# Start-up loading and splitting of the first two weight tiles, reorganised into column halves

A Trainium2 kernel in raw Bass, reviewed for correctness before it was run.

## The reference

~~~python
import jax, jax.numpy as jnp
from jax import lax
import numpy as np
D_MODEL = 1024
BATCH = 1
SEQ = 128
DEPTH = 2
DEC_BATCH = 1
DEC_SEQ = 512
PAST_LEN = 128
GRID_W = 64
D_SSM = 1024
HEAD_DIM_SSM = 64
N_HEADS_SSM = D_SSM // HEAD_DIM_SSM
N_GROUPS_SSM = 4
D_STATE = 128
D_CONV = 5
SSD_CHUNK = 128
CONV_DIM = D_SSM + 2 * N_GROUPS_SSM * D_STATE
D_GMLP = 1024
N_GROUPS_GMLP = 8
GMLP_GROUP_DIM = D_GMLP // N_GROUPS_GMLP
GMLP_CHUNK = 128
IN_SIZES = (CONV_DIM, D_SSM, 2 * N_HEADS_SSM, D_GMLP, D_GMLP, D_GMLP, D_MODEL, D_MODEL)
D_IN = CONV_DIM + D_SSM + 2 * N_HEADS_SSM + 3 * D_GMLP + 2 * D_MODEL
EPS = 1e-6
kernel_name = 'hybrid_ssd_gmlp_diffusion_step'
def _split_points(sizes):
    pts, acc = [], 0
    for s in sizes[:-1]:
        acc += s
        pts.append(acc)
    return pts
def rms_norm(x, w):
    xf = x.astype(jnp.float32)
    y = xf * lax.rsqrt(jnp.mean(xf * xf, axis=-1, keepdims=True) + EPS)
    return (y * w.astype(jnp.float32)).astype(x.dtype)
def layer_norm(x, w, b):
    xf = x.astype(jnp.float32)
    mu = jnp.mean(xf, axis=-1, keepdims=True)
    xc = xf - mu
    y = xc * lax.rsqrt(jnp.mean(xc * xc, axis=-1, keepdims=True) + EPS)
    return (y * w.astype(jnp.float32) + b.astype(jnp.float32)).astype(x.dtype)
def _dwconv(x, w, b):
    y = lax.conv_general_dilated(x, w[:, None, :], window_strides=(1,), padding='SAME',
                                 dimension_numbers=('NWC', 'WIO', 'NWC'),
                                 feature_group_count=x.shape[-1])
    return y + b
def _grid_to_col_major(t, rows):
    b, l = t.shape[:2]
    rest = t.shape[2:]
    return t.reshape((b, rows, GRID_W) + rest).swapaxes(1, 2).reshape((b, l) + rest)
def _col_major_to_grid(t, rows):
    b, l = t.shape[:2]
    rest = t.shape[2:]
    return t.reshape((b, GRID_W, rows) + rest).swapaxes(1, 2).reshape((b, l) + rest)
def _segsum(a):
    cs = jnp.cumsum(a, axis=-1)
    diff = cs[..., :, None] - cs[..., None, :]
    t = a.shape[-1]
    mask = jnp.tril(jnp.ones((t, t), dtype=bool))
    return jnp.where(mask, diff, -jnp.inf)
def _ssd_scan(x, dt, a, b_mat, c_mat, h0):
    bsz, l, h, p = x.shape
    n = b_mat.shape[-1]
    rep = h // b_mat.shape[2]
    nc = l // SSD_CHUNK
    bh = jnp.repeat(b_mat, rep, axis=2).reshape(bsz, nc, SSD_CHUNK, h, n)
    chh = jnp.repeat(c_mat, rep, axis=2).reshape(bsz, nc, SSD_CHUNK, h, n)
    xc = (x * dt[..., None]).reshape(bsz, nc, SSD_CHUNK, h, p)
    a_dt = (dt * a).reshape(bsz, nc, SSD_CHUNK, h).transpose(0, 3, 1, 2)
    a_cum = jnp.cumsum(a_dt, axis=-1)
    lmat = jnp.exp(_segsum(a_dt))
    y_diag = jnp.einsum('bclhn,bcshn,bhcls,bcshp->bclhp', chh, bh, lmat, xc)
    decay_states = jnp.exp(a_cum[..., -1:] - a_cum)
    states = jnp.einsum('bcshn,bhcs,bcshp->bchpn', bh, decay_states, xc)
    states = jnp.concatenate([h0[:, None], states], axis=1)
    chunk_decay = jnp.exp(_segsum(jnp.pad(a_cum[..., -1], ((0, 0), (0, 0), (1, 0)))))
    new_states = jnp.einsum('bhzc,bchpn->bzhpn', chunk_decay, states)
    states_in, final = new_states[:, :-1], new_states[:, -1]
    y_off = jnp.einsum('bclhn,bchpn,bhcl->bclhp', chh, states_in, jnp.exp(a_cum))
    return (y_diag + y_off).reshape(bsz, l, h, p), final
def _ssd_branch(xbc_raw, dt_raw, z, h0, conv_w, conv_b, dt_bias, a_log, d_skip, ssm_norm_w, rows):
    col_major = rows is not None
    if col_major:
        xbc_raw = _grid_to_col_major(xbc_raw, rows)
        dt_raw = _grid_to_col_major(dt_raw, rows)
    xbc = jax.nn.silu(_dwconv(xbc_raw, conv_w, conv_b))
    bsz, l, _ = xbc.shape
    xs, bm, cm = jnp.split(xbc, [D_SSM, D_SSM + N_GROUPS_SSM * D_STATE], axis=-1)
    f32 = jnp.float32
    xs = xs.reshape(bsz, l, N_HEADS_SSM, HEAD_DIM_SSM).astype(f32)
    bm = bm.reshape(bsz, l, N_GROUPS_SSM, D_STATE).astype(f32)
    cm = cm.reshape(bsz, l, N_GROUPS_SSM, D_STATE).astype(f32)
    dt = jax.nn.softplus(dt_raw.astype(f32).reshape(bsz, l, 2, N_HEADS_SSM) + dt_bias.astype(f32))
    a = -jnp.exp(a_log.astype(f32))
    h0 = h0.astype(f32)
    y_f, h_f = _ssd_scan(xs, dt[:, :, 0], a[0], bm, cm, h0[:, 0])
    y_b, h_b = _ssd_scan(jnp.flip(xs, 1), jnp.flip(dt[:, :, 1], 1), a[1],
                         jnp.flip(bm, 1), jnp.flip(cm, 1), h0[:, 1])
    y = y_f + jnp.flip(y_b, 1) + d_skip.astype(f32)[:, None] * xs
    y = y.reshape(bsz, l, D_SSM).astype(z.dtype)
    if col_major:
        y = _col_major_to_grid(y, rows)
    y = rms_norm(y * jax.nn.silu(z), ssm_norm_w)
    return y, jnp.stack([h_f, h_b], axis=1)
def _gmlp_branch(u_raw, v_raw, z, ln_w, ln_b, w_sp, b_sp):
    u = jax.nn.gelu(u_raw)
    v = layer_norm(jax.nn.gelu(v_raw), ln_w, ln_b)
    bsz, l, _ = v.shape
    vg = v.reshape(bsz, l // GMLP_CHUNK, GMLP_CHUNK, N_GROUPS_GMLP, GMLP_GROUP_DIM)
    s = jnp.einsum('gts,bnsgc->bntgc', w_sp, vg) + b_sp.T[None, None, :, :, None]
    return u * s.reshape(bsz, l, D_GMLP) * jax.nn.silu(z)
def _layer(x, mod, h0, lw, rows):
    (w_in, norm_w, conv_w, conv_b, dt_bias, a_log, d_skip, ssm_norm_w, w_out_m,
     sgu_ln_w, sgu_ln_b, w_sp, b_sp, w_out_g, w_out) = lw
    shift, scale, gate = jnp.split(mod, 3, axis=-1)
    h = rms_norm(x, norm_w) * (1 + scale[:, None]) + shift[:, None]
    proj = h @ w_in
    xbc_raw, z_m, dt_raw, u_raw, v_raw, z_g, gl_m, gl_g = jnp.split(
        proj, _split_points(IN_SIZES), axis=-1)
    y_m, h_fin = _ssd_branch(xbc_raw, dt_raw, z_m, h0, conv_w, conv_b, dt_bias, a_log,
                             d_skip, ssm_norm_w, rows)
    y_g = _gmlp_branch(u_raw, v_raw, z_g, sgu_ln_w, sgu_ln_b, w_sp, b_sp)
    merged = jax.nn.sigmoid(gl_m) * (y_m @ w_out_m) + jax.nn.sigmoid(gl_g) * (y_g @ w_out_g)
    return x + gate[:, None] * (merged @ w_out), h_fin
def setup_inputs(seed: int = 0) -> dict:
    key = jax.random.key(seed)
    ks = jax.random.split(key, 24)
    nrm = jax.random.normal
    f32 = jnp.float32
    dt_lo = CONV_DIM + D_SSM
    dt_hi = dt_lo + 2 * N_HEADS_SSM
    w_in = nrm(ks[5], (DEPTH, D_MODEL, D_IN), f32) * D_MODEL ** -0.5
    w_in = w_in.at[:, :, dt_lo:dt_hi].multiply(0.1)
    dt_init = jnp.exp(jax.random.uniform(ks[8], (DEPTH, 2, N_HEADS_SSM), f32,
                                         np.log(1e-3), np.log(1e-1)))
    dt_bias = dt_init + jnp.log(-jnp.expm1(-dt_init))
    return {
        'x_prompt': nrm(ks[0], (BATCH, SEQ, D_MODEL), f32),
        'x_sample': nrm(ks[1], (DEC_BATCH, DEC_SEQ, D_MODEL), f32),
        'state_ssm': 0.5 * nrm(ks[2], (DEC_BATCH, DEPTH, 2, N_HEADS_SSM, HEAD_DIM_SSM, D_STATE), f32),
        'c': nrm(ks[3], (DEC_BATCH, D_MODEL), f32),
        'c_ctx': nrm(ks[4], (D_MODEL,), f32),
        'w_ada': nrm(ks[6], (DEPTH, D_MODEL, 3 * D_MODEL), f32) * 0.5 * D_MODEL ** -0.5,
        'b_ada': 0.01 * nrm(ks[7], (DEPTH, 3 * D_MODEL), f32),
        'norm_w': 1.0 + 0.1 * nrm(ks[9], (DEPTH, D_MODEL), f32),
        'w_in': w_in,
        'conv_w': nrm(ks[10], (DEPTH, D_CONV, CONV_DIM), f32) * D_CONV ** -0.5,
        'conv_b': 0.01 * nrm(ks[11], (DEPTH, CONV_DIM), f32),
        'dt_bias': dt_bias,
        'a_log': jnp.log(jax.random.uniform(ks[12], (DEPTH, 2, N_HEADS_SSM), f32, 1.0, 16.0)),
        'd_skip': 1.0 + 0.1 * nrm(ks[13], (DEPTH, N_HEADS_SSM), f32),
        'ssm_norm_w': 1.0 + 0.1 * nrm(ks[14], (DEPTH, D_SSM), f32),
        'w_out_m': nrm(ks[15], (DEPTH, D_SSM, D_MODEL), f32) * D_SSM ** -0.5,
        'sgu_ln_w': 1.0 + 0.1 * nrm(ks[16], (DEPTH, D_GMLP), f32),
        'sgu_ln_b': 0.1 * nrm(ks[17], (DEPTH, D_GMLP), f32),
        'w_sp': nrm(ks[18], (DEPTH, N_GROUPS_GMLP, GMLP_CHUNK, GMLP_CHUNK), f32) * GMLP_CHUNK ** -0.5,
        'b_sp': 1.0 + 0.1 * nrm(ks[19], (DEPTH, N_GROUPS_GMLP, GMLP_CHUNK), f32),
        'w_out_g': nrm(ks[20], (DEPTH, D_GMLP, D_MODEL), f32) * D_GMLP ** -0.5,
        'w_out': nrm(ks[21], (DEPTH, D_MODEL, D_MODEL), f32) * D_MODEL ** -0.5,
        'final_norm_w': 1.0 + 0.1 * nrm(ks[22], (D_MODEL,), f32),
    }
def reference(x_prompt, x_sample, state_ssm, c, c_ctx, w_ada, b_ada, norm_w, w_in, conv_w,
              conv_b, dt_bias, a_log, d_skip, ssm_norm_w, w_out_m, sgu_ln_w, sgu_ln_b,
              w_sp, b_sp, w_out_g, w_out, final_norm_w):
    rows = x_sample.shape[1] // GRID_W
    h_ctx = x_prompt
    h_lat = x_sample
    h0_ctx = jnp.zeros((x_prompt.shape[0], 2, N_HEADS_SSM, HEAD_DIM_SSM, D_STATE), jnp.float32)
    silu_c = jax.nn.silu(c)
    silu_cctx = jax.nn.silu(c_ctx)[None, :]
    ctx_states = []
    for i in range(DEPTH):
        lw = (w_in[i], norm_w[i], conv_w[i], conv_b[i], dt_bias[i], a_log[i], d_skip[i],
              ssm_norm_w[i], w_out_m[i], sgu_ln_w[i], sgu_ln_b[i], w_sp[i], b_sp[i],
              w_out_g[i], w_out[i])
        mod_ctx = silu_cctx @ w_ada[i] + b_ada[i]
        mod_lat = silu_c @ w_ada[i] + b_ada[i]
        h_ctx, st = _layer(h_ctx, mod_ctx, h0_ctx, lw, None)
        ctx_states.append(st.astype(x_prompt.dtype))
        h_lat, _ = _layer(h_lat, mod_lat, state_ssm[:, i], lw, rows if i % 2 == 1 else None)
    new_state_ssm = jnp.stack(ctx_states, axis=1)
    y_prompt = rms_norm(h_ctx, final_norm_w)
    y_sample = rms_norm(h_lat, final_norm_w)
    return (y_prompt, y_sample, new_state_ssm)
_drawn_inputs = setup_inputs
def setup_inputs(seed=0):
    import zlib
    import numpy as np
    out = dict(_drawn_inputs(seed))
    spreads = {}
    factors = {'conv_b': 2.886,
     'd_skip': 12.576,
     'sgu_ln_w': 5.518,
     'sgu_ln_b': 4.897,
     'b_sp': 5.325,
     'ssm_norm_w': 2.768}
    for name, (base, spread) in spreads.items():
        noise = np.random.default_rng([zlib.crc32(name.encode()), seed]).standard_normal(out[name].shape)
        drawn = base * np.exp(spread * noise) if base else spread * noise
        out[name] = __import__('jax').numpy.asarray(drawn.astype(out[name].dtype))
    for name, factor in factors.items():
        out[name] = (out[name] * factor).astype(out[name].dtype)
    return out
~~~

## The kernel before

This version passed the check below.

Parts that the change does not touch are left out, as marked.

~~~python
from contextlib import ExitStack
import concourse.bass as bass
from concourse import mybir
P = 128
DEPTH, DM = 2, 1024
KC = DM // P
CTX, LAT = 128, 512
TOK = CTX + LAT
HALF = TOK // 2
GW, GH = 64, LAT // 64
NCH = TOK // P
NH, HD, NG = 16, 64, 4
HPG = NH // NG
GC = HPG * HD
TAPS = 5
PAD = TAPS // 2
CW = CTX + PAD + LAT
LAT0 = CTX + PAD
RAW = CW + 2 * PAD
PITCH = (RAW + 7) // 8 * 8
NCONV = 16
EPS = 1e-6
NT = NCONV + 8 + 16 + 8 + 32 + 8
N_TILES = 1 + NT
LAST = ((0, 3), (3, 5))
LAST_KS = (((0, 1), (1, 3), (3, 5), (5, 6), (6, 8)), ((0, 1), (1, 3), (3, 5), (5, 7), (7, 8)))
V_AT = (3, 4, 6, 7, 13, 15, 17, 19)
VT = 4
VKS = KC // VT
CONV_AT = tuple(p for p in range(24) if p not in V_AT)
T_UZ, T_G, T_ZM, T_M, T_OUT = 24, 40, 56, 64, 80
GLM_AT = (T_M, T_M + 1) + tuple(T_M + 2 * j for j in range(2, 8))
OM_AT = (T_M + 2, T_M + 3) + tuple(T_M + 2 * j + 1 for j in range(2, 8))
RAWT = NRAW = 3
DTG = 4
WQ = 4
KS = [k + KC // 2 * half for k in range(KC // 2) for half in (0, 1)]
# ... lines 38 to 59 left out
ACC_USES = accumulator_uses()
def weight_at(p):
    if p in CONV_AT:
        return 1 + CONV_AT.index(p)
# ... lines 64 to 67 left out
    if p >= T_M:
        return 51 + 4 * GLM_AT.index(p) if p in GLM_AT else 52 + 4 * OM_AT.index(p)
    if p >= T_ZM:
        return 41 + p - T_ZM
    return 49 + 4 * ((p - T_G) // 2) + (p - T_G) % 2
F32 = mybir.dt.float32
F32R = mybir.dt.float32r
ALU = mybir.AluOpType
ACT = mybir.ActivationFunctionType
AXX = mybir.AxisListType.X
A_UNITS = [(c, g) for g in range(NG) for c in range(NCH)]
B_UNITS = [(c, g) for c in range(NCH) for g in range(NG)]
NU = len(A_UNITS)
A_AT = [(20 + a, 2) for a in range(5)] + [(25 + a // 3, 2 + 3 * (a % 3)) for a in range(16)]
CUMS_AT = V_AT[VT - 1] + 1
XS_AT = {p + 1: j for j, p in enumerate(CONV_AT[8:])}
XG_AT = {p + 5: j for j, p in enumerate(CONV_AT[8:])}
XG_LAST = max(XG_AT)
BS_AT = ({1: (0,), 2: (1,), 5: (2,), 7: (3,)}, {2: (0, 1), 5: (2,), 7: (3,)})
BG_AT = {8: (0, 1), 10: (2,), 11: (3,)}
BS_ROW = (6, 7, 5, 6)
READY_AT = {3: (("b", 0), ("b", 1)), 4: (("b", 2), ("b", 3)), 9: (("x", 0),), 10: (("x", 1), ("a", 0), ("a", 1)), 11: (("x", 2),), 12: (("x", 3), ("a", 2)),
            13: (("a", 3),), 14: (("x", 4), ("a", 4)), 15: (("a", 5), ("x", 5), ("a", 6))}
V_BANK = (3, 2)
BN_AT = [8 * 25 + at for at in (3, 7, 10, 12, 15)]
PBB_AT = (27, 8)
SP_AT = [(29, 4), (30, 4), (31, 4), (33, 4), (35, 4), (37, 4), (38, 6), (39, 6)]
B_AT = [divmod(8 * T_G + 6 * b, 8) for b in range(NU + 2)]
B_AT = [(T_G - 2, 4), (T_G - 1, 8)] + [(p, k + 1) for p, k in B_AT[2:]]
STANDS = sorted([(at, "a", n) for n, at in enumerate(A_AT) if n > 0]
                + [(PBB_AT, "pbb", 0)]
                + [(at, "sp", n) for n, at in enumerate(SP_AT)] + [(at, "b", n) for n, at in enumerate(B_AT)])
def stands(p):
    return [(at[1], what, n) for at, what, n in STANDS if at[0] == p]
JOBS_FIRST = [(0, q, h) for h in (0, 1) for q in (1, 0)]
NF = len(JOBS_FIRST)
JOBS_LATER = [(0, 2, 0), (0, 2, 1)] + [(1, q, h) for q in (1, 0, 2) for h in (0, 1)]
ADA_AT = [[T_ZM + 3, T_ZM + 5, T_ZM + 7] + [T_M + n for n in range(17)] + [T_OUT + n + 1 for n in range(4)],
          [T_M + n + 1 for n in range(8)]]
ADA_BASE = (0, 24)
JOB_AT = [{T_M + 2: 1, T_M + 6: 2, T_M + 10: 3, T_M + 14: 4, T_OUT + 1: 5, T_OUT + 5: 6}, {T_M + 6: 7, T_M + 10: 8}]
SUMS_AT = {T_OUT: 5, T_OUT + 4: 6}
def ada_step(L, p):
    return ADA_BASE[L] + ADA_AT[L].index(p + 1) if p + 1 in ADA_AT[L] else None
def order_act():
    out = [(8 * (T_UZ + n + 1), "uz", n) for n in range(16)] + [(8 * (T_G + 2 * j + 1), "glg", j) for j in range(8)]
    out += [(8 * p + k + 0.5, what, n) for (p, k), what, n in STANDS if p > T_UZ and what in ("a", "b")]
    out += [(8 * 25 + 4, "store", 7), (8 * 27 + 4, "root", 0), (8 * 27 + 1, "wsphi", 0)] + [(8 * p + k + 5, "yghi", j) for j, (p, k) in enumerate(SP_AT)]
    return [(what, n) for at, what, n in sorted(out)]
def order_dve():
    out = [(8 * (T_UZ + n + 1) + 1, "uz", n) for n in range(1, 16, 2)]
    out += [(8 * (T_G + 2 * j + 2) + 1, "og", j) for j in range(8)]
    out += [(8 * p + k - 1.5, "a", n) for n, (p, k) in enumerate(A_AT) if 7 <= n < NU]
    out += [(at, "bn", c) for c, at in enumerate(BN_AT)] + [(8 * 26 + 7.5, "var", 0), (8 * 27 + 5, "rv", 0),
                                                                             (8 * 28 + 1.5, "pbb", 0), (8 * 27 + 4, "wsplo", 0)]
    out += [(8 * 26 + 1, "turn", 6), (8 * 27 + 1, "turn", 7)]
    out += [(8 * 27 + 6 + 3 * c, "ln", c) for c in range(NCH)] + [(8 * (31 + i) + 1.5, "scan", i) for i in range(6)]
    for j, (p, k) in enumerate(SP_AT):
        out += [(8 * p + k + 4, "sp", j), (8 * p + k + 7, "yglo", j)]
    out += [(8 * p + k, "b", n) for n, (p, k) in enumerate(B_AT)]
    return [(what, n) for at, what, n in sorted(out)]
class Chain:
    def __init__(self, eng, sem):
        self.eng, self.sem, self.n = eng, sem, 0
    def mark(self, ins):
        ins.then_inc(self.sem, 1)
        self.n += 1
        return self.n
    def wait(self, n=None):
        self.eng.wait_ge(self.sem, self.n if n is None else n)
    def link(self, ins):
        self.mark(ins)
        self.wait()
def build(nc, xT, wts, wada, cT, bada, normw, finalw, ssmw, convw, dtb, alog, dskip, lnw, lnb,
          wsp, bsp, h0, yT, st_out, x_mid, cum_dram):
    ctx = ExitStack()
    mga_dram = nc.dram_tensor("mga_dram", (P, KC, TOK), F32, kind="Internal").ap()
    xs_dram = nc.dram_tensor("xs_dram", (KC, NCH, P, P), F32, kind="Internal").ap()
    bs_dram = nc.dram_tensor("bs_dram", (NG, NCH, P, P), F32, kind="Internal").ap()
    xf_dram = nc.dram_tensor("xf_dram", (P, KC, TOK), F32, kind="Internal").ap()
    ex_dram = nc.dram_tensor("ex_dram", (DEPTH, NG, 2, HPG, TOK), F32, kind="Internal").ap()
# ... lines 149 to 161 left out
    ACTB = KC * TOK * 4
# ... lines 163 to 165 left out
    h_pre = place("h_pre", [P, KC, TOK], r_hl)
    w_st = new("w_st", [P, 2, KC * P])
    w_hi = new("w_hi", [P, 2, KC * P], F32R)
    w_lo = new("w_lo", [P, 2, KC * P], F32R)
    r_v = region(ACTB)
    v_tok = place("v_tok", [P, KC, NCH, P], r_v)
# ... lines 172 to 264 left out
    acc = [ctx.enter_context(nc.psum_tensor(f"acc{i}", [P, 2, 512], F32)) for i in range(2)]
    X = [ctx.enter_context(nc.psum_tensor(f"X{i}", [P, 512], F32)) for i in range(4)]
    def sem(name):
        return ctx.enter_context(nc.semaphore(name))
    w_landed = [sem("w_landed0"), sem("w_landed1")]
    w_split, tile_done, w_go = sem("w_split"), sem("tile_done"), sem("w_go")
    acc_free = [sem("acc_free0"), sem("acc_free1")]
    consts_in, consts_made, x_in = sem("consts_in"), sem("consts_made"), sem("x_in")
# ... lines 273 to 313 left out
    mga_out = [sem("mga_out0"), sem("mga_out1")]
    s_act, s_dve, s_pool = sem("s_act"), sem("s_dve"), sem("s_pool")
    def ada_first(n):
        return ada_pre[:, n, :, :] if n < 4 * NF - 1 else ada_st[:, 0, :, :]
    def job_rows(n):
        return acc[n][:, 0, :] if n < 2 else X[2][:, :]
    DT_FIRST = (X[3][:, 0:HALF], X[1][:, 0:HALF], X[1][:, HALF:HALF + 2])
    def dt_sums(L):
        a = acc_of(("dt", L)) if L > 0 else None
        return (a[:, 0, 0:HALF], a[:, 1, 0:HALF], a[:, 1, HALF:HALF + 2]) if L > 0 else DT_FIRST
    def acc_of(t):
        return acc[ACC_USES[t][0]]
    def f(ap):
        return ap.bitcast(F32)
    def chunk_off(c):
        return 0 if c == 0 else LAT0 + P * (c - 1)
    def xcols(pair, c):
        return pair[1][:, 0:P] if c == 0 else pair[0][:, P * (c - 1):P * c]
    def sq_base(n):
        return (KC - 1) * n
    def evacuated(eng, t):
        eng.wait_ge(acc_free[ACC_USES[t][0]], ACC_USES[t][1] + 1)
    def raw_buf(p):
        return c_buf[2 if p in ("dt", 2) else 3]
    def halves(buf):
        return buf[:, 0:TOK].rearrange("p (b n) -> p b n", b=2)
    def store_y(eng, n):
        part, (k0, k1) = [(part, ks) for part in range(len(LAST)) for ks in LAST_KS[part]][n]
        rows = slice(P * LAST[part][0], P * LAST[part][1])
        eng.dma_start(yT[:, k0:k1, rows], xr[:, k0:k1, rows]).then_inc(out_done, 16)
    block = ctx.enter_context(nc.Block())
    @block.sync
    def _(sp):
        def weight(t, slot):
            L, p = divmod(t, NT)
            at = L * (N_TILES) + weight_at(p)
            dst, src = w_st[:, slot, :], wts[at, :, :]
            if p in V_AT:
                n, part = VKS * P, V_AT.index(p) % VT
                dst = dst.rearrange("p (t n) -> p t n", t=VT)
                src = wts[at - part:at - part + VT, :, n * part:n * (part + 1)].rearrange("t p n -> p t n")
            sp.dma_start(dst, src).then_inc(w_landed[slot], 16)
        def ada(n):
            if n >= 2:
                sp.wait_ge(ada_used, n - 1)
            L, q, hf = JOBS_LATER[n // 4]
            sp.dma_start(ada_st[:, n % 2, :, :], wada[L, q, hf, n % 4, :, :, :]).then_inc(ada_in[n % 2], 16)
        def dt_weight(L):
            sp.dma_start(dtw[:, :, :], wts[L * (N_TILES), :, :].rearrange("p (k n) -> p k n", n=P)[:, :, 0:32])\
                .then_inc(dtw_in, 16)
        def b_gather(L, g):
            sp.wait_ge(tile_done, L * NT + RAWT)
            if g == 3:
                sp.wait_ge(bt_ready, NG * L + 1)
            sp.wait_ge(bs_stored[g], 32 * (L + 1))
            src = bs_dram[g, :, :, :].rearrange("c (b f) (q t) -> q f (c b) t", f=32, t=32)
            for q in range(4):
                sp.dma_start(bs[g][32 * q:32 * (q + 1), :, :, :].rearrange("p c b t -> p (c b) t"), src[q])\
                    .then_inc(bs_in[g], 16)
        def x_gather(L, j):
            if j >= 2:
                sp.wait_ge(xt_done, 8 * L + j - 1)
            else:
                sp.wait_ge(bt_ready, NG * (L + 1))
            sp.wait_ge(xs_stored[j % 2], 32 * (KC // 2 * L + j // 2 + 1))
            src = xs_dram[j, :, :, :].rearrange("c (b f) (q t) -> q f (c b) t", f=32, t=32)
            for q in range(4):
                sp.dma_start(xs[j % 2][32 * q:32 * (q + 1), :, :, :].rearrange("p c b t -> p (c b) t"), src[q])\
                    .then_inc(xs_in[j % 2], 16)
            sp.dma_start(xf_dram[:, j, 0:CTX], xo[:, j % 2, 0:CTX]).then_inc(xf_stored[j % 2], 16)
            sp.dma_start(xf_dram[:, j, CTX:TOK], xo[:, j % 2, LAT0:LAT0 + LAT]).then_inc(xf_stored[j % 2], 16)
        def load_consts():
            for dst, src in ((convw_sb, convw), (dtb_sb, dtb), (finalw_sb, finalw), (ssmw_sb, ssmw),
                             (dskip_sb, dskip), (lnw_sb, lnw)):
                dst = dst[0:32] if dst is dtb_sb else dst[:]
                sp.dma_start(dst, src).then_inc(consts_in, 16)
        sp.dma_start(c_sb[:, :, :], cT).then_inc(c_in, 16)
        sp.dma_start(xr[:, 0:KC // 2, :], xT[:, 0:KC // 2, :]).then_inc(x_half, 16)
        sp.dma_start(xr[:, KC // 2:KC, :], xT[:, KC // 2:KC, :]).then_inc(x_in, 16)
        sp.dma_start(bada_sb[:, :, :], bada).then_inc(norm_in, 16)
        sp.dma_start(normw_sb[:, :, :], normw).then_inc(norm_in, 16)
        sp.dma_start(ea[:, :], alog).then_inc(norm_in, 16)
        for n in range(4 * NF):
            L, q, hf = JOBS_FIRST[n // 4]
            sp.dma_start(ada_first(n), wada[L, q, hf, n % 4, :, :, :]).then_inc(pre_in[n // 2], 16)
            if n == 7:
                dt_weight(0)
                weight(0, 0)
            if n == 11:
                weight(1, 1)
        load_consts()
        for t in range(2, DEPTH * NT):
            L, p = divmod(t, NT)
            sp.wait_ge(w_split, WQ * (t - 1))
            weight(t, t % 2)
            for g in BG_AT.get(p, ()):
                b_gather(L, g)
            if p in XG_AT:
                x_gather(L, XG_AT[p])
            if p == XG_LAST + 1:
                for half in xf_stored:
                    sp.wait_ge(half, 32 * KC // 2 * (L + 1))
                sp.dma_start(wsp_sb[:, :, :], wsp[L, :, :, :]).then_inc(wsp_in, 16)
                sp.dma_start(pbb[:, :, :].rearrange("p g n -> p (g n)"), bsp[L:L + 1, :].partition_broadcast(P))\
                    .then_inc(wsp_in, 16)
            j = (p - T_G - 5) // 2
            if 0 <= j < KC and p == T_G + 2 * j + 5:
                evacuated(sp, L * NT + T_G + 2 * j + 1)
                sp.dma_start(mga_dram[:, j, :], c_buf[(1, 4)[j % 2]][:, :]).then_inc(mga_out[j % 2], 16)
            if p == T_ZM + 1:
                sp.wait_ge(tile_done, L * NT + T_ZM)
                for half in xf_stored:
                    sp.wait_ge(half, 32 * KC // 2 * (L + 1))
                for i, k in enumerate((slice(0, KC // 2), slice(KC // 2, KC))):
                    sp.dma_start(xf[:, k, :], xf_dram[:, k, :]).then_inc(xf_in[i], 16)
            if p == T_ZM + 5:
                sp.wait_ge(tile_done, L * NT + T_ZM)
                for half in mga_out:
                    sp.wait_ge(half, 16 * KC // 2 * (L + 1))
                sp.dma_start(mga[:, :, :], mga_dram).then_inc(mga_in, 16)
            if L < DEPTH - 1 and p == T_OUT + 3:
                evacuated(sp, L * NT + OM_AT[KC - 1])
                dt_weight(L + 1)
# ... lines 437 to 446 left out
        sp.wait_ge(x_stored, 16)
    @block.gpsimd
    def _(pool):
        own = Chain(pool, s_pool)
        nc.gpsimd.memset(tri[:, :, :], 1.0)
        nc.gpsimd.memset(maskb[:, :], 1.0)
        nc.gpsimd.memset(ident[:, :], 0.0)
        nc.gpsimd.memset(ones[:, :], 1.0)
        own.link(nc.gpsimd.memset(eps_sb[:, :], EPS))
        for d in range(2):
            nc.gpsimd.affine_select(out=tri[:, d, :], in_=tri[:, d, :], compare_op=ALU.is_ge, fill=0.0,
                                    base=-d, pattern=[[1, P]], channel_multiplier=-1)
        nc.gpsimd.affine_select(out=maskb[:, :], in_=maskb[:, :], compare_op=ALU.is_ge, fill=0.0,
                                base=0, pattern=[[-1, P]], channel_multiplier=1)
        nc.gpsimd.affine_select(out=ident[:, :], in_=ident[:, :], compare_op=ALU.not_equal, fill=1.0,
                                base=0, pattern=[[-1, P]], channel_multiplier=1).then_inc(consts_made, 1)
        def quarter(w, slot, q):
            return w[:, slot, :].rearrange("p (b q n) -> p q b n", b=2, n=P)[:, q, :, :]
        def split(slot, landed, done):
            pool.wait_ge(w_landed[slot], landed)
            if done is not None:
                pool.wait_ge(tile_done, done)
                pool.sem_inc(w_go, 1)
        def split_hi(slot, q):
            nc.gpsimd.tensor_copy(quarter(w_hi, slot, q), quarter(w_st, slot, q)).then_inc(s_pool, 1)
        def split_lo(slot, q, n):
            pool.wait_ge(s_pool, n)
            nc.gpsimd.tensor_tensor(quarter(w_lo, slot, q), quarter(w_st, slot, q), f(quarter(w_hi, slot, q)),
                                    ALU.subtract).then_inc(w_split, 1)
        base = own.n
        for slot in range(2):
            split(slot, 16, None)
            split_hi(slot, 0)
            for q in range(WQ):
                if q + 1 < WQ:
                    split_hi(slot, q + 1)
                split_lo(slot, q, base + WQ * slot + q + 1)
        with pool.Fori(1, DEPTH * NT // 2) as i:
            for slot in range(2):
                split(slot, 16 * i + 16, 2 * i + slot - 1)
                split_hi(slot, 0)
                for q in range(WQ):
                    if q + 1 < WQ:
                        split_hi(slot, q + 1)
                    split_lo(slot, q, 2 * WQ * i + (base + WQ * slot + q + 1))
    @block.tensor
    def _(pe):
        mm = nc.tensor.matmul
        def acc_ready(t):
            at, n = ACC_USES[t]
            if n > 0:
                pe.wait_ge(acc_free[at], n)
        def v_tile(t, part, ready=None, hooks=()):
            j, L = V_AT.index(t % NT) // VT, t // NT
            a, s = acc_of(t), t % 2
            outs = ((2, X[0][:, :]), (3, X[1][:, :]), (4, X[V_BANK[j]][:, :]), (0, a[:, 0, :]), (1, a[:, 1, :]))
            if part == 0:
                if j > 0:
                    pe.wait_ge(v_made, 2 * L + j)
                if ready is not None:
                    pe.wait_ge(hpre_ready, 8 * (ready[2] + 1))
            step = 0
            for i in range(VKS):
                k = VKS * part + i
                pe.wait_ge(w_split, WQ * t + 3 + i)
                if ready is not None:
                    for r in ready[0:2]:
                        pe.wait_ge(r, 8 * ready[2] + k + 1)
                for c, out in outs:
                    if k == 0 and c == 4:
                        if j == 0 and L == 0:
                            pe.wait_ge(dtu_ready, 1)
                        if j > 0:
                            pe.wait_ge(cum_ready, L + 1)
                    if k == 0 and c == 0:
                        acc_ready(t)
                    for n, (w, x) in enumerate(((w_hi, h_hi), (w_lo, h_hi), (w_hi, h_lo))):
                        last = mm(out.rearrange("p (t n) -> p t n", t=VT), x[:, k, P * c:P * (c + 1)],
                                  w[:, s, :].rearrange("p (t k n) -> p k t n", t=VT, n=P)[:, i, :, :],
                                  start=(k == 0 and n == 0), stop=(k == KC - 1 and n == 2))
                    step += 1
                    if step == VKS * NCH:
                        last.then_inc(tile_done, 1)
                    for at, hook in hooks:
                        if step == -(-at * VKS * NCH // KC):
                            hook()
        def tile(t, hi, lo, ready=None, hooks=(), more=0, ks=KS):
            acc_ready(t)
            for n, k in enumerate(ks):
                last = chunk(t, k, hi, lo, ready, more)
                if n == KC - 1:
                    last.then_inc(tile_done, 1)
                for at, hook in hooks:
                    if at == n + 1:
                        hook()
        def split_in(t, k):
            pe.wait_ge(w_split, WQ * t + k % WQ + 1)
        def chunk(t, k, hi, lo, ready=None, more=0):
            a, s, cols = acc_of(t), t % 2, slice(k * P, (k + 1) * P)
            split_in(t, k)
            for n, (w, x) in enumerate(((w_hi, hi), (w_lo, hi), (w_hi, lo))):
                if ready is not None and n != 1:
                    pe.wait_ge(ready[n // 2], 8 * ready[2] + k + 1)
                for hf in range(2):
                    n1 = HALF + hf * more
                    last = mm(a[:, hf, 0:n1], w[:, s, cols], x[:, k, hf * HALF:hf * HALF + n1],
                              start=(k == 0 and n == 0), stop=(k == KC - 1 and n == 2))
            return last
        def dt_part(L, half):
            sums = dt_sums(L)
            if half == 0 and L > 0:
                acc_ready(("dt", L))
            pe.wait_ge(dts_ready, 2 * L + half + 1)
            for hf, at, n, v in ((0, 0, CTX, 0), (0, CTX, HALF - CTX, 1), (1, 0, HALF, 1)):
                for j in range(DTG):
                    k = DTG * half + j
                    mm(sums[hf][32 * j:32 * j + 32, at:at + n], dts[:, k, v, :], xr[:, k, hf * HALF + at:hf * HALF + at + n],
                       start=(half == 0 and at == 0), stop=(half == 1 and hf == 0 and at > 0))
        def dt_shift(L):
            sums = dt_sums(L)
            for k in range(KC):
                j = k % DTG
                last = mm(sums[2][32 * j:32 * j + 32, :], dtw[:, k, :], mods[:, 3 * L, :, k],
                          start=False, stop=(k >= DTG))
            last.then_inc(dt_done, 1)
        def opening(hi, lo):
# ... lines 573 to 636 left out
        def last_tiles(t, hi, lo):
            for part, (c0, c1) in enumerate(LAST):
                rows = slice(P * c0, P * c1)
                for j in range(2):
# ... lines 641 to 643 left out
                    for at, k in enumerate(KS):
                        if part == 0:
                            split_in(t + j, k)
                        cols = slice(k * P, (k + 1) * P)
                        for n, (w, x) in enumerate(((w_hi, hi), (w_lo, hi), (w_hi, lo))):
                            last = mm(a[:, part, 0:P * (c1 - c0)], w[:, s, cols], x[:, k, rows],
                                      start=(k == 0 and n == 0), stop=(k == KC - 1 and n == 2))
# ... lines 651 to 723 left out
        def b_burst(L, b):
            base = NU * L
            if b >= 4:
                pe.wait_ge(y_out, base + b - 3)
            if b >= 2:
                u = b - 2
# ... lines 730 to 741 left out
            if b < NU:
# ... lines 743 to 746 left out
                else:
                    pe.wait_ge(gm_ready, base + b)
                last = mm(X[2][:, 0:P], bc[:, g, off:off + P], bc[:, 4 + g, off:off + P], start=True, stop=True)
            if b >= 3 and b % 2 == 1:
                pe.wait_ge(m_ready, base + b - 1)
                for s, u in enumerate((b - 3, b - 2)):
                    c, g = B_UNITS[u]
# ... lines 754 to 793 left out
        for L in range(DEPTH):
# ... lines 795 to 804 left out
            else:
                pe.wait_ge(sh_ready, 2 * L)
                tile(T0, p_hi, p_lo, ready=(phi_ready, plo_ready, L - 1), more=2,
                     hooks=[(4, lambda: stat_mm(2 * L)), (6, lambda: stat_bc(2 * L))])
                for half in range(2):
                    dt_part(L, half)
                dt_shift(L)
            for p in range(1 if L > 0 else 2, T_G):
# ... lines 813 to 816 left out
                rows, more = ((p_hi, p_lo), 2) if raw_rows else (h, 0)
                ready = (hhi_ready, h_ready, L) if L > 0 and RAWT <= p < RAWT + 3 else None
                if p in V_AT:
                    v_tile(T0 + p, V_AT.index(p) % VT, hooks=hooks, ready=ready)
# ... lines 821 to 824 left out
            for j in range(8):
                p = T_G + 2 * j
                tile(T0 + p, *h, hooks=within(p))
                tile(T0 + p + 1, yg_hi, yg_lo, ready=(yghi_ready, yg_ready, L) if j == 0 else None,
                     hooks=within(p + 1))
            for j in range(8):
                tile(T0 + T_ZM + j, *h, hooks=within(T_ZM + j))
            for p in range(T_M, T_OUT):
                if p in GLM_AT:
                    tile(T0 + p, *h, hooks=[(5, lambda: stat_mm(2 * L + 1))] if p == GLM_AT[1] else [])
                else:
                    tile(T0 + p, ym_hi, ym_lo, ready=(ymhi_ready, ym_ready, L) if p == OM_AT[0] else None,
                         hooks=[(3, lambda: stat_bc(2 * L + 1))] if p == OM_AT[0] else [])
                if p in JOB_AT[L]:
                    job_mm(JOB_AT[L][p])
            for j in range(8):
                if L == DEPTH - 1 and j >= 6:
                    if j == 6:
                        last_tiles(T0 + T_OUT + j, mh_hi, mh_lo)
                    continue
                tile(T0 + T_OUT + j, mh_hi, mh_lo, ready=(mhi_ready, mh_ready, L) if j == 0 else None,
                     ks=range(KC) if j == 0 else KS,
                     hooks=[(4, lambda: job_mm(JOB_AT[L][T_OUT + 5]))] if j == 6 and L == 0 else [])
# ... lines 848 to 850 left out
    def _(act):
        own = Chain(act, s_act)
        A = nc.scalar.activation
# ... lines 854 to 1205 left out
    def _(dve):
        own = Chain(dve, s_dve)
        TT, STT, TS = nc.vector.tensor_tensor, nc.vector.scalar_tensor_tensor, nc.vector.tensor_scalar
# ... lines 1209 to 1212 left out
        def ada(n):
# ... lines 1214 to 1220 left out
            for kk in range(2):
                k = 2 * part + kk
                for v in range(2):
                    o, w, s = ada_acc[job % 2][:, v, :], src[:, kk, :], sc[:, 1, k, v:v + 1]
                    ins = TS(o, w, s, None, ALU.mult) if k == 0 else \
                        STT(out=o, in0=w, scalar=s, in1=o, op0=ALU.mult, op1=ALU.add)
                    if kk == 1 and v == 1:
# ... lines 1228 to 1276 left out
        own.link(STT(out=sc[:, 1, :, :], in0=sc[:, 0, :, :], scalar=1.0, in1=c_sb[:, :, :], op0=ALU.add, op1=ALU.mult))
        own.link(TS(sc[:, 1, :, :], sc[:, 1, :, :], 0.5, None, ALU.mult))
        nc.vector.tensor_copy(scp[:, :, 0:2], sc[:, 1, :, :]).then_inc(sc_ready, 1)
        for k in range(KC):
# ... lines 1281 to 1289 left out
        for L in range(DEPTH):
# ... lines 1291 to 1294 left out
            SEG = ((0, slice(0, CTX), X[1][:, 0:CTX]), (1, slice(CTX, TOK), X[0][:, 0:LAT]))
            if L == 0:
                SEG = ((0, slice(0, CTX), c_buf[4][:, 0:CTX]), SEG[1])
            def h_low(k):
                dve.wait_ge(hhi_ready, 8 * L + k + 1)
                for v, cols, r in SEG:
                    last = STT(out=h_lo[:, k, cols], in0=h_pre[:, k, cols], scalar=mods[:, 3 * L, v, k:k + 1],
                               in1=f(h_hi[:, k, cols]), op0=ALU.add, op1=ALU.subtract)
                last.then_inc(h_ready, 1)
            def before(k):
# ... lines 1305 to 1308 left out
            def unscaled(p):
# ... lines 1310 to 1315 left out
                if p == "dt":
                    TS(bsh[:, RAWT, :], cols, dtb_sb[:, L:L + 1], None, ALU.add)
                else:
                    nc.vector.tensor_copy(bsh[:, p, :], cols)
# ... lines 1320 to 1324 left out
            if L == 0:
                dve.wait_ge(rbc_ready, 1)
                dve.wait_ge(rs_ready, 1)
                for half in range(2):
                    k0 = KC // 2 * half
                    if half == 1:
                        dve.wait_ge(ea_ready, 1)
                        for d in range(DEPTH):
                            TS(hrows[0:32, 2 + d, :], ident[0:32, 0:32], ea[:, d:d + 1], None, ALU.mult)
                        job_out(2)
                    before(k0)
                    before(k0 + 1)
                    dt_scaled(0, k0, k0 + KC // 2)
                    before(k0 + 2)
                    if half == 1:
                        before(k0 + 3)
                    job_out(2 * half + 1)
                    if half == 0:
                        before(k0 + 3)
                    for k in range(k0, k0 + KC // 2):
                        h_low(k)
                dve.wait_ge(consts_in, 16 * 6)
                own.link(TS(convw_sb[:, :, :, :], convw_sb[:, :, :, :], 0.5, None, ALU.mult))
                dve.wait_ge(dtrow_ready, 1)
                for v in range(2):
                    last = TS(hrows[:, v, :], sel[:, :], bsh[:, RAWT, v:v + 1], None, ALU.mult)
                last.then_inc(hrows_ready, 1)
            else:
# ... lines 1353 to 1380 left out
            def dt_plus():
                dve.wait_ge(dte_ready, L + 1)
                TS(u, e, 1.0, None, ALU.add).then_inc(dtu_ready, 1)
                dve.wait_ge(dtu_ready, L + 1)
                STT(out=e, in0=u, scalar=1.0, in1=e, op0=ALU.subtract, op1=ALU.subtract)
            def dt_finish():
                dve.wait_ge(dtl_ready, L + 1)
                own.link(nc.vector.reciprocal(u, u))
                own.link(TT(e, e, u, ALU.mult))
                own.link(TT(lu, lu, e, ALU.subtract))
                own.link(STT(out=tm[:, :, 0:32], in0=dtv, scalar=0.0, in1=lu, op0=ALU.max, op1=ALU.add))
                STT(out=tm[:, :, 32:64], in0=tm[:, :, 0:32], scalar=-1.0,
                    in1=ea_bc[:, L, :].unsqueeze(1).broadcast_to([P, NCH, 32]), op0=ALU.mult, op1=ALU.mult)\
                    .then_inc(tm_ready, 1)
            def decay_args():
# ... lines 1396 to 1398 left out
                tot = X[3][:, 160:320].rearrange("p (c d h) -> p d c h", d=2, h=NH)
                TS(ncf[:, :, :], cf, -1.0, None, ALU.mult)
                nc.vector.tensor_copy(ebs[:, :, :], eb)
                nc.vector.tensor_copy(ex[:, 1, :, :], eb)
# ... lines 1403 to 1405 left out
            def cum_rows():
                for at, sign in ((0, 1.0), (32, -1.0), (64, 1.0)):
                    rows = slice(at, at + NH)
                    TS(cum_t[rows, P:TOK], X[2][rows, :], sign, None, ALU.mult)
                    last = TS(cum_t[rows, 0:P], X[3][rows, 320:320 + P], sign, None, ALU.mult)
                last.then_inc(cum_ready, 1)
            def state_weights():
# ... lines 1413 to 1567 left out
            for what, n in order_dve():
# ... lines 1569 to 1588 left out
                elif what == "wsplo":
                    dve.wait_ge(wsphi_ready, L + 1)
                    TT(wsp_lo[:, :, :], wsp_sb[:, :, :], f(wsp_hi[:, :, :]), ALU.subtract).then_inc(wsplo_ready, 1)
                elif what == "rv":
                    dve.wait_ge(vroot, L + 1)
                    own.link(nc.vector.reciprocal(rv[:, :, :], rv[:, :, :]))
                elif what == "ln":
                    TS(v_tok[:, :, n, :], v_tok[:, :, n, :], mv[:, n, 0:1], rv[:, n, 0:1], ALU.subtract, ALU.mult)\
                        .then_inc(ln_ready, 1)
                elif what == "scan":
# ... lines 1599 to 1611 left out
                elif what == "yglo":
                    dve.wait_ge(yghi_ready, 8 * L + n + 1)
                    TT(yg_lo[:, n, :], c_buf[4][:, :], f(yg_hi[:, n, :]), ALU.subtract).then_inc(yg_ready, 1)
                elif what == "og":
                    t = T0 + T_G + 2 * n + 1
# ... lines 1617 to 1626 left out
            def later(p):
                n = ada_step(L, p)
                if n is not None:
                    ada(4 + n)
            dcol = lnb_sb
# ... lines 1632 to 1642 left out
            for j in range(8):
# ... lines 1644 to 1669 left out
                STT(out=ym_lo[:, j, :], in0=c_buf[1][:, :], scalar=ssmw_sb[:, L, j:j + 1], in1=f(ym_hi[:, j, :]),
                    op0=ALU.mult, op1=ALU.subtract).then_inc(ym_ready, 1)
                later(T_ZM + j)
            def merge_lo(k):
                dve.wait_ge(mhi_ready, 8 * L + k + 1)
                TT(mh_lo[:, k, :], mg[:, k, :], f(mh_hi[:, k, :]), ALU.subtract).then_inc(mh_ready, 1)
            rstd(2 * L + 1)
            for j in range(8):
# ... lines 1678 to 1700 left out
            for j in range(8):
# ... lines 1702 to 1718 left out
                if L < DEPTH - 1:
                    dve.wait_ge(phi_ready, 8 * L + j + 1)
                    for v, cols in ((0, slice(0, CTX)), (1, slice(CTX, TOK))):
                        last = STT(out=p_lo[:, j, cols], in0=xr[:, j, cols], scalar=amul[:, L + 1, v, j:j + 1],
                                   in1=f(p_hi[:, j, cols]), op0=ALU.mult, op1=ALU.subtract)
                    last.then_inc(plo_ready, 1)
                    if j == 6:
                        dve.wait_ge(sh_ready, 2 * L + 1)
                        TT(p_lo[:, :, TOK:TOK + 2], mods[:, 3 * (L + 1), :, :].rearrange("p v k -> p k v"),
                           f(p_hi[:, :, TOK:TOK + 2]), ALU.subtract).then_inc(sh_ready, 1)
                        dt_scaled(L + 1, 0, KC)
        t = DEPTH * NT - 2
# ... lines 1731 to 1774 left out
def kernel(**inputs):
# ... lines 1776 to 1794 left out
    s5 = np.stack([glg_t, og_t, glm_t, om_t], axis=2).reshape(DEPTH, 32, P, KC * P)
    wts = np.concatenate([tiles(dt), xbc_t[:, 8:], xbc_t[:, :8], v_t, uz, zm_t, s5, out_t], axis=1)
    wts = wts.reshape(DEPTH * N_TILES, P, KC * P)
    wada = a["w_ada"].reshape(DEPTH, 4, 2, P, 3, 2, 512).transpose(0, 4, 5, 1, 3, 2, 6)
    x = np.concatenate([a["x_prompt"][0], a["x_sample"][0]], axis=0)
    xT = x.T.reshape(KC, P, TOK).transpose(1, 0, 2)
    conv = np.concatenate([a["conv_w"], a["conv_b"][:, None, :]], axis=1)
    conv = conv.reshape(DEPTH, TAPS + 1, NCONV, P).transpose(3, 0, 2, 1)
    h0 = a["state_ssm"][0].reshape(DEPTH, 2, DM, P).transpose(0, 1, 3, 2)
    ins = {
        "xT": xT, "wts": wts, "wada": wada,
        "cT": cols(np.stack([a["c_ctx"], a["c"][0]])).transpose(0, 2, 1),
        "bada": cols(a["b_ada"].reshape(DEPTH * 3, DM)), "normw": cols(a["norm_w"]),
        "finalw": cols(a["final_norm_w"]), "ssmw": cols(a["ssm_norm_w"]), "convw": conv,
        "dtb": a["dt_bias"].reshape(DEPTH, 32).T, "alog": a["a_log"].reshape(DEPTH, 32).T,
        "dskip": np.broadcast_to(a["d_skip"][None], (P, DEPTH, NH)), "lnw": cols(a["sgu_ln_w"]),
        "lnb": a["sgu_ln_b"], "wsp": a["w_sp"].transpose(0, 3, 1, 2), "bsp": a["b_sp"].reshape(DEPTH, DM),
        "h0": h0,
# ... lines 1813 to 1815 left out
    aps = {k: nc.dram_tensor(f"in_{k}", v.shape, F32, kind="ExternalInput").ap() for k, v in ins.items()}
    yT = nc.dram_tensor("yT", (P, KC, TOK), F32, kind="ExternalOutput").ap()
    st = nc.dram_tensor("st", (DEPTH, 2, P, DM), F32, kind="ExternalOutput").ap()
    x_mid = nc.dram_tensor("x_mid", (P, KC, TOK), F32, kind="Internal").ap()
    cum_dram = nc.dram_tensor("cum_dram", (DEPTH, 2 * NH, TOK), F32, kind="Internal").ap()
# ... lines 1821 to 1823 left out
    new = np.asarray(r.results[0]["st"]).transpose(0, 1, 3, 2).reshape(1, DEPTH, 2, NH, HD, P)
    return (np.ascontiguousarray(y[None, :CTX]), np.ascontiguousarray(y[None, CTX:]), np.ascontiguousarray(new))
~~~

## The change

The first two weight tiles are fetched as two 512-column halves each, so that Pool can begin the hi/lo split and the tensor engine its first chunks before the whole of both tiles has arrived. The first halves go out among the modulation weights, and the second halves follow all of them. Pool splits half 0 of both tiles, then half 1 of both, in pieces of two k-chunks. The table `FIRST_SPLIT` tells the tensor engine and the loader which `w_split` count covers each piece, and the steady loop's landing count moves up by one DMA.

~~~diff
--- before.py
+++ after.py
@@ -93,8 +93,9 @@
 PBB_AT = (27, 8)
 SP_AT = [(29, 4), (30, 4), (31, 4), (33, 4), (35, 4), (37, 4), (38, 6), (39, 6)]
 B_AT = [divmod(8 * T_G + 6 * b, 8) for b in range(NU + 2)]
 B_AT = [(T_G - 2, 4), (T_G - 1, 8)] + [(p, k + 1) for p, k in B_AT[2:]]
+FIRST_SPLIT = ((1, 2, 5, 6), (3, 4, 7, 8))
 STANDS = sorted([(at, "a", n) for n, at in enumerate(A_AT) if n > 0]
                 + [(PBB_AT, "pbb", 0)]
                 + [(at, "sp", n) for n, at in enumerate(SP_AT)] + [(at, "b", n) for n, at in enumerate(B_AT)])
 def stands(p):
@@ -352,8 +353,11 @@
                 n, part = VKS * P, V_AT.index(p) % VT
                 dst = dst.rearrange("p (t n) -> p t n", t=VT)
                 src = wts[at - part:at - part + VT, :, n * part:n * (part + 1)].rearrange("t p n -> p t n")
             sp.dma_start(dst, src).then_inc(w_landed[slot], 16)
+        def half_weight(t, half):
+            cols = slice(4 * P * half, 4 * P * (half + 1))
+            sp.dma_start(w_st[:, t, cols], wts[weight_at(t), :, cols]).then_inc(w_landed[t], 16)
         def ada(n):
             if n >= 2:
                 sp.wait_ge(ada_used, n - 1)
             L, q, hf = JOBS_LATER[n // 4]
@@ -397,15 +401,17 @@
             L, q, hf = JOBS_FIRST[n // 4]
             sp.dma_start(ada_first(n), wada[L, q, hf, n % 4, :, :, :]).then_inc(pre_in[n // 2], 16)
             if n == 7:
                 dt_weight(0)
-                weight(0, 0)
+                half_weight(0, 0)
             if n == 11:
-                weight(1, 1)
+                half_weight(1, 0)
+        half_weight(0, 1)
+        half_weight(1, 1)
         load_consts()
         for t in range(2, DEPTH * NT):
             L, p = divmod(t, NT)
-            sp.wait_ge(w_split, WQ * (t - 1))
+            sp.wait_ge(w_split, WQ * (t - 1) if t > 2 else FIRST_SPLIT[0][-1])
             weight(t, t % 2)
             for g in BG_AT.get(p, ()):
                 b_gather(L, g)
             if p in XG_AT:
@@ -472,19 +478,24 @@
         def split_lo(slot, q, n):
             pool.wait_ge(s_pool, n)
             nc.gpsimd.tensor_tensor(quarter(w_lo, slot, q), quarter(w_st, slot, q), f(quarter(w_hi, slot, q)),
                                     ALU.subtract).then_inc(w_split, 1)
-        base = own.n
-        for slot in range(2):
-            split(slot, 16, None)
-            split_hi(slot, 0)
-            for q in range(WQ):
-                if q + 1 < WQ:
-                    split_hi(slot, q + 1)
-                split_lo(slot, q, base + WQ * slot + q + 1)
+        base, made = own.n, 0
+        for half in range(2):
+            for slot in range(2):
+                split(slot, 16 * (half + 1), None)
+                for n in range(2):
+                    cols = slice(2 * P * (2 * half + n), 2 * P * (2 * half + n + 1))
+                    nc.gpsimd.tensor_copy(w_hi[:, slot, cols], w_st[:, slot, cols]).then_inc(s_pool, 1)
+                for n in range(2):
+                    cols = slice(2 * P * (2 * half + n), 2 * P * (2 * half + n + 1))
+                    made += 1
+                    pool.wait_ge(s_pool, base + made)
+                    nc.gpsimd.tensor_tensor(w_lo[:, slot, cols], w_st[:, slot, cols], f(w_hi[:, slot, cols]),
+                                            ALU.subtract).then_inc(w_split, 1)
         with pool.Fori(1, DEPTH * NT // 2) as i:
             for slot in range(2):
-                split(slot, 16 * i + 16, 2 * i + slot - 1)
+                split(slot, 16 * i + 32, 2 * i + slot - 1)
                 split_hi(slot, 0)
                 for q in range(WQ):
                     if q + 1 < WQ:
                         split_hi(slot, q + 1)
@@ -539,9 +550,9 @@
                 for at, hook in hooks:
                     if at == n + 1:
                         hook()
         def split_in(t, k):
-            pe.wait_ge(w_split, WQ * t + k % WQ + 1)
+            pe.wait_ge(w_split, WQ * t + k % WQ + 1 if t > 1 else FIRST_SPLIT[t][k // 2])
         def chunk(t, k, hi, lo, ready=None, more=0):
             a, s, cols = acc_of(t), t % 2, slice(k * P, (k + 1) * P)
             split_in(t, k)
             for n, (w, x) in enumerate(((w_hi, hi), (w_lo, hi), (w_hi, lo))):
~~~

## The check

The check is the build for the chip, then a run in the instruction-level simulator with its race detector on. The run must end, and the outputs must be finite and agree with the reference within bounds. The ways it can end:

A. it passes
B. a data race: two accesses to the same memory (SBUF, PSUM or DRAM) that nothing orders, a PSUM bank conflict among them
C. a semaphore race: a wait that different increments can meet, or an increment or clear that is not ordered with a wait and can change what the wait sees
D. deadlock or hang: instructions wait on each other for ever, whether the build finds the cycle, the simulator stops, or the run times out
E. NaN or inf turns up in an output or on the way
F. wrong values: finite, but they differ from the reference by more than the check allows
G. a read of memory that was never written or still holds another tile's data, or an access out of bounds
H. the build refuses the kernel: no space, an operand or instruction that the hardware rules do not allow, or a check of the builder such as low-precision accumulation
I. the chip stops the program with an error

## The review, before the run

**`w_split` numbering.** Pool runs half 0 slot 0 (counts 1, 2), half 0 slot 1 (3, 4), half 1 slot 0 (5, 6), half 1 slot 1 (7, 8). Each piece is `2 * P` columns, so it holds k = 2m and 2m+1. `FIRST_SPLIT = ((1, 2, 5, 6), (3, 4, 7, 8))` indexed by `k // 2` matches. From tile 2 on, the old quarter layout and `WQ * t + k % WQ + 1` apply, and eight increments have preceded. Safe.

**`s_pool`.** `base` is 1 from the single `own.link`. In block b the copies raise it to base+2b+1 and base+2b+2, and `made` takes the same values. Eight copies in all, so the loop's `2 * WQ * i + (base + WQ * slot + q + 1)` at i=1 still names the right copy. Safe.

**Reuse of `w_st`.** Tile 2 overwrites slot 0 after `w_split` reaches `FIRST_SPLIT[0][-1]` = 6, which covers both halves of tile 0. Tile 3 waits for 8. Safe.

**Later `w_landed` counts.** Tile 2i+slot is the slot's (i+2)th DMA, so 16·i+32 is right: 48 at i=1. Each of these loads is issued only after the previous contents of its slot were split, so only one is in flight per slot.

**Shapes and addresses.** `weight_at(0)` = 1 and `weight_at(1)` = 2. Source and destination are both [128, 512], and the four halves cover both tiles exactly. The fp32r operands are still produced by the same copy and subtract. No operand is read unwritten if the landing waits hold.

**Progress.** SP issues all four halves without waiting. Pool depends only on those DMAs in the opening, and the tensor engine's `w_split` waits only on Pool. No cycle among these. `KS` takes k=4 second, which could only cost time in a tile that uses that order.

**The opening's `w_landed` waits: least trusted.** SP issues `half_weight(0, 0)` at n=7 and `half_weight(0, 1)` after the loop. Both do `.then_inc(w_landed[t], 16)` on the same semaphore. Between them SP issues only more `dma_start`s. No wait on `w_landed`, `w_split` or anything else separates the two, so both can be in flight. Slot 1 has the same pattern between n=11 and the end.

Pool then executes `split(slot, 16 * (half + 1), None)`, which for half 0 is `w_landed[slot] >= 16`. Sixteen is now an intermediate value of two unordered DMAs. For instance, 12 engine increments from the first half and 4 from the second reach 16 while part of columns 0:512 is still missing. The Trainium skill, "DMA: Bandwidth & Descriptors", describes this case: two DMAs in flight on one semaphore can satisfy the first one's wait early, and a shared queue does not order their completion. Issue order on SP therefore does not close the doubt.

Before the change the wait was sound. Each slot had one DMA in flight, and the next was held back by `sp.wait_ge(w_split, ...)`. The wait for 32 is sound even now, because it needs both halves in full.

The rest of the kernel avoids this shape. `x_half` and `x_in` are separate for two consecutive loads of `xr`. `xf_in[i]` has one semaphore per half, and `pre_in[n // 2]` one per pair of loads. `ada_in[n % 2]` is guarded by `ada_used`. A single count would have done in these places if same-queue DMAs were taken as ordered.

Values in the simulated run may well be right, since the first half is issued eight or four modulation loads earlier. The race detector judges ordering, and it should object to the wait for 16 on `w_landed[0]`. A separate semaphore for each half, or an SP wait on `w_landed[t]` before the second half, would remove the fault.

Chances: A 13%, B 5%, C 77%, D 1%, E 0.5%, F 1%, G 1%, H 1%, I 0.5%.

Forecast: C.

## The result

The version failed with a semaphore race.

~~~text
SemaphoreRace: Pool (I-877) waits for semaphore $100 w_landed0 >= 16, which can be met by SP (I-177) (incremented it to 16) and also by SP (I-187) (incremented it to 32): on hardware the wait may pass after either.
~~~

## The repair

A later version passed the same check. Against the failing version:

~~~diff
--- before.py
+++ after.py
@@ -261,19 +261,19 @@
     eps_sb = new("eps_sb", [P, 1])
     warm = new("warm", [P, 1])
     lnb_sb = new("lnb_sb", [P, KC])
     bsh = new("bsh", [P, RAWT + 1, 2])
     sel = new("sel", [P, 32])
     acc = [ctx.enter_context(nc.psum_tensor(f"acc{i}", [P, 2, 512], F32)) for i in range(2)]
     X = [ctx.enter_context(nc.psum_tensor(f"X{i}", [P, 512], F32)) for i in range(4)]
     def sem(name):
         return ctx.enter_context(nc.semaphore(name))
-    w_landed = [sem("w_landed0"), sem("w_landed1")]
+    w_landed, w_half = [sem("w_landed0"), sem("w_landed1")], [sem("w_half0"), sem("w_half1")]
     w_split, tile_done, w_go = sem("w_split"), sem("tile_done"), sem("w_go")
     acc_free = [sem("acc_free0"), sem("acc_free1")]
     consts_in, consts_made, x_in = sem("consts_in"), sem("consts_made"), sem("x_in")
     norm_in, x_half = sem("norm_in"), sem("x_half")
     x_stored, out_done, wsp_in = sem("x_stored"), sem("out_done"), sem("wsp_in")
     st_in, st_stored = sem("st_in"), sem("st_stored")
     ada_in = [sem("ada_in0"), sem("ada_in1")]
     ada_used, ada_mm = sem("ada_used"), sem("ada_mm")
     pre_in = [sem(f"pre_in{i}") for i in range(2 * NF)]
@@ -350,19 +350,19 @@
             at = L * (N_TILES) + weight_at(p)
             dst, src = w_st[:, slot, :], wts[at, :, :]
             if p in V_AT:
                 n, part = VKS * P, V_AT.index(p) % VT
                 dst = dst.rearrange("p (t n) -> p t n", t=VT)
                 src = wts[at - part:at - part + VT, :, n * part:n * (part + 1)].rearrange("t p n -> p t n")
             sp.dma_start(dst, src).then_inc(w_landed[slot], 16)
         def half_weight(t, half):
             cols = slice(4 * P * half, 4 * P * (half + 1))
-            sp.dma_start(w_st[:, t, cols], wts[weight_at(t), :, cols]).then_inc(w_landed[t], 16)
+            sp.dma_start(w_st[:, t, cols], wts[weight_at(t), :, cols]).then_inc((w_half, w_landed)[half][t], 16)
         def ada(n):
             if n >= 2:
                 sp.wait_ge(ada_used, n - 1)
             L, q, hf = JOBS_LATER[n // 4]
             sp.dma_start(ada_st[:, n % 2, :, :], wada[L, q, hf, n % 4, :, :, :]).then_inc(ada_in[n % 2], 16)
         def dt_weight(L):
             sp.dma_start(dtw[:, :, :], wts[L * (N_TILES), :, :].rearrange("p (k n) -> p k n", n=P)[:, :, 0:32])\
                 .then_inc(dtw_in, 16)
         def b_gather(L, g):
@@ -464,43 +464,42 @@
                                     base=-d, pattern=[[1, P]], channel_multiplier=-1)
         nc.gpsimd.affine_select(out=maskb[:, :], in_=maskb[:, :], compare_op=ALU.is_ge, fill=0.0,
                                 base=0, pattern=[[-1, P]], channel_multiplier=1)
         nc.gpsimd.affine_select(out=ident[:, :], in_=ident[:, :], compare_op=ALU.not_equal, fill=1.0,
                                 base=0, pattern=[[-1, P]], channel_multiplier=1).then_inc(consts_made, 1)
         def quarter(w, slot, q):
             return w[:, slot, :].rearrange("p (b q n) -> p q b n", b=2, n=P)[:, q, :, :]
         def split(slot, landed, done):
             pool.wait_ge(w_landed[slot], landed)
-            if done is not None:
-                pool.wait_ge(tile_done, done)
-                pool.sem_inc(w_go, 1)
+            pool.wait_ge(tile_done, done)
+            pool.sem_inc(w_go, 1)
         def split_hi(slot, q):
             nc.gpsimd.tensor_copy(quarter(w_hi, slot, q), quarter(w_st, slot, q)).then_inc(s_pool, 1)
         def split_lo(slot, q, n):
             pool.wait_ge(s_pool, n)
             nc.gpsimd.tensor_tensor(quarter(w_lo, slot, q), quarter(w_st, slot, q), f(quarter(w_hi, slot, q)),
                                     ALU.subtract).then_inc(w_split, 1)
         base, made = own.n, 0
         for half in range(2):
             for slot in range(2):
-                split(slot, 16 * (half + 1), None)
+                pool.wait_ge((w_half, w_landed)[half][slot], 16)
                 for n in range(2):
                     cols = slice(2 * P * (2 * half + n), 2 * P * (2 * half + n + 1))
                     nc.gpsimd.tensor_copy(w_hi[:, slot, cols], w_st[:, slot, cols]).then_inc(s_pool, 1)
                 for n in range(2):
                     cols = slice(2 * P * (2 * half + n), 2 * P * (2 * half + n + 1))
                     made += 1
                     pool.wait_ge(s_pool, base + made)
                     nc.gpsimd.tensor_tensor(w_lo[:, slot, cols], w_st[:, slot, cols], f(w_hi[:, slot, cols]),
                                             ALU.subtract).then_inc(w_split, 1)
         with pool.Fori(1, DEPTH * NT // 2) as i:
             for slot in range(2):
-                split(slot, 16 * i + 32, 2 * i + slot - 1)
+                split(slot, 16 * i + 16, 2 * i + slot - 1)
                 split_hi(slot, 0)
                 for q in range(WQ):
                     if q + 1 < WQ:
                         split_hi(slot, q + 1)
                     split_lo(slot, q, 2 * WQ * i + (base + WQ * slot + q + 1))
     @block.tensor
     def _(pe):
         mm = nc.tensor.matmul
         def acc_ready(t):
~~~

## Which parts matter

Each of these was run through the same check:

- only the part of the repair at lines 270 to 270 (from `w_landed = [sem("w_landed0"), sem("w_landed1")]`) of the failing version: failed with a semaphore race, as before
- only the part of the repair at lines 497 to 497 (from `split(slot, 16 * i + 32, 2 * i + slot - 1)`) of the failing version: failed with a semaphore race, as before
- the repair without its part at lines 359 to 359 (from `sp.dma_start(w_st[:, t, cols], wts[weight_at(t), :, cols]).then_inc(w_`) of the failing version: deadlocked ("DeadlockException: Deadlock detected! / simulate(): machine quiescent with 29 timeline(s) still parked — deadlock: /   core 0 I-1092: parked on SemWait { wait: SyncWait { sync_type: semaphore, id: 104, ant_name: Some("w_split"), wait_mode: sem_ge_imm, wait_value: Some(1), wait_reg: None }, receive_overhead_ns: 12 }")
- the repair without its part at lines 473 to 475 (from `if done is not None:`) of the failing version: passed the check
- the repair without its part at lines 497 to 497 (from `split(slot, 16 * i + 32, 2 * i + slot - 1)`) of the failing version: deadlocked ("DeadlockException: Deadlock detected! / simulate(): machine quiescent with 52 timeline(s) still parked — deadlock: /   core 0 I-12074: parked on SemWait { wait: SyncWait { sync_type: semaphore, id: 105, ant_name: Some("tile_done"), wait_mode: sem_ge_imm, wait_value: Some(3), wait_reg: None }, receive_overhead_ns: 4 }")

## Why

**The fault.** `half_weight` loads both halves of a tile and signals both on one semaphore: `.then_inc(w_landed[t], 16)`. SP issues `half_weight(0, 0)` at n=7 and `half_weight(0, 1)` after the loop over `4 * NF` = 16 loads. Nothing between them waits for the first half to land.

Pool's opening then runs `split(slot, 16 * (half + 1), None)`. For half 0 this is `pool.wait_ge(w_landed[slot], landed)` with 16. Two DMAs that may be in flight together both add to that count, so 16 does not identify the first half.

**The message.** It names SP I-177 and I-187. Between the two halves of tile 0, SP issues the loads n=8 to 11, `half_weight(1, 0)` and the loads n=12 to 15. That is nine DMAs, which agrees with a distance of ten if each is one instruction. In the run the first raised the count to 16 and the second to 32. The checker objects because either could meet the wait.

Slot 1 has the same shape, with four loads and `half_weight(0, 1)` between its halves. The message names only `w_landed0`, so whether slot 1 would be reported too is not shown.

**What removes it.** The repair adds `w_half` and signals the first half there: `.then_inc((w_half, w_landed)[half][t], 16)`. Pool waits with `pool.wait_ge((w_half, w_landed)[half][slot], 16)`. Now only the first half can raise `w_half[t]`. On `w_landed[t]` the second half is the only opening DMA, and the next load of the slot is held until `w_split` reaches 6 or 8. Each wait has one possible source, so this is a cure and does not merely silence the check.

**What the part runs show.**
- The declaration at line 270 alone leaves the semaphore race, since nothing uses `w_half`.
- Line 497 alone also leaves it.
- Without line 359 the run deadlocks. Pool's first opening wait is for `w_half[0]` to reach 16, and no DMA increments it. The reported wait, `w_split` at 1, matches `FIRST_SPLIT[0][0]`, which only Pool's first split can supply.
- Without line 497 the run deadlocks as well. `w_landed[0]` gets 16 from the second half and 16 from tile 2, which is 32. Pool at i=1, slot 0 waits for 16 + 32 = 48. The missing 16 is tile 4's load, and before it SP waits for `WQ * (4 - 1)` = 12 on `w_split`, which stands at 8 until Pool splits tile 2. Pool and SP wait for each other. The reported wait for `tile_done` at 3 follows, because tile 2 is never split; which engine owns I-12074 is not shown.
- Without the change at lines 473 to 475 the version passes. That part is tidying, since `split` is no longer called with `None`.

Line 497 is therefore no part of the race itself. It must follow the move of one increment to `w_half`.

**Not settled.** Another repair would keep one semaphore and have SP wait for `w_landed[t]` at 16 before issuing the second half; this is not run. The new Pool wait line was not removed on its own. No run shows wrong values from the failing version.

## On a chip

It can do harm: Pool could split columns of `w_st` that have not landed, because the Trainium skill's page "DMA: Bandwidth & Descriptors" says that two DMAs in flight on one semaphore can satisfy the first one's wait early, and reports stale data from this on trn2. Here four modulation loads stand between the halves of slot 1 and eight between those of slot 0, along with a half of the other tile, so some DMA engines would have to lag far behind others. How often that happens is not shown.

## The review in hindsight

The review chose C and named the wait that the tool reported. The deciding step was to look for a wait between the two increments: "No wait on `w_landed`, `w_split` or anything else separates the two, so both can be in flight." It also refused issue order on SP as an excuse, and contrasted the old code, where `sp.wait_ge(w_split, ...)` held back the second DMA of a slot.

The expectation that the simulated values might still be right does not conflict with the result: the message shows the first half raising the count to 16 and the second to 32.

There is one small flaw, in the suggested remedy. "A separate semaphore for each half" was offered with no word about the steady loop's `16 * i + 32`. Moving the first half off `w_landed` takes 16 from that count, and the run without the change at line 497 deadlocked for this reason. The review had already worked out the value 48 at i=1, so the consequence could have been counted there.

## What to carry to other kernels

When one DMA is cut into two, look at the semaphore that both now increment. If nothing makes the second wait for the first to land, a wait for the first multiple of 16 no longer identifies the first piece, even when one engine issues both in order. Give each piece its own semaphore, or hold back the second. Then recount every later wait on the old semaphore, because a count that is one DMA too high can deadlock the loop.
